# A change to a kernel

A Trainium2 kernel in raw Bass. Each change is traced through the code before it is run; then its result is given, and at the end why.

## The inputs

From the reference program:

~~~python
D_MODEL = 2048
BATCH = 1
SEQ = 512
DEPTH = 2
HEAD_DIM = 64
MIX_WIDTH = D_MODEL // 4
BRANCH_W = MIX_WIDTH // 2
N_HEADS = BRANCH_W // HEAD_DIM
N_IN_PARTS = 8
ROPE_THETA = 10000.0
DIL_PAIRS = ((128, 1), (512, 4), (2048, 16))
DIL_STEPS = 128
MOBA_BLOCK = 256
MOBA_TOPK = 3
DIFF_HEAD_DIM = HEAD_DIM // 2
Q_BLOCK = 128
RMS_EPS = 1e-6
N_ODD = DEPTH // 2
DEPTH_2 = 1
D_MIX = D_MODEL
D_A = D_MIX // 4
D_B = D_MIX // 4
D_C = D_MIX // 4
D_D = D_MIX // 4
GDN_HEAD_DIM = 128
GDN_HEADS = D_A // GDN_HEAD_DIM
GDN_CONV = 4
GDN_CHUNK = 64
GDN_CHUNK_LOG2 = 6
LRU_BLOCKS = 8
LRU_BLOCK_DIM = D_B // LRU_BLOCKS
LRU_CONV = 4
LRU_C = 8.0
SGU_GROUPS = 4
SGU_GROUP_DIM = D_C // SGU_GROUPS
SGU_CHUNK = 128
SCONV_WIDTH = 3
D_FF = (D_MODEL * 11) // 4
FFN_CONV = 3
IN_SIZES = (D_A, D_A, D_A, D_A, GDN_HEADS, GDN_HEADS, D_B, D_B, 2 * D_C, D_D, D_D, D_D)
N_IN = 4 * D_A + 2 * GDN_HEADS + 2 * D_B + 2 * D_C + 3 * D_D
EPS = 1e-6
_drawn_inputs = setup_inputs
def setup_inputs(seed=0):
    out = dict(first_inputs(seed))
    for name, value in second_inputs(seed + 1).items():
        if name != "x":
            out[name + "_2"] = value
    return out
def setup_inputs(seed=0):
    import zlib
    import numpy as np
    out = dict(_drawn_inputs(seed))
    spreads = {}
    factors = {'diff_lam': 3.224,
     'diff_subln_g': 6.403,
     'lru_ba_2': 64.0,
     'lru_bx_2': 33.249,
     'sgu_ln_b_2': 22.615,
     'ffn_conv_b_2': 6.853,
     'lru_conv_b_2': 3.219}
    for name, (base, spread) in spreads.items():
        noise = np.random.default_rng([zlib.crc32(name.encode()), seed]).standard_normal(out[name].shape)
        drawn = base * np.exp(spread * noise) if base else spread * noise
        out[name] = __import__('jax').numpy.asarray(drawn.astype(out[name].dtype))
    for name, factor in factors.items():
        out[name] = (out[name] * factor).astype(out[name].dtype)
    return out
~~~

## The kernel

This version passes the check below. Parts that the changes do not touch are left out, as marked.

~~~python
from contextlib import ExitStack
import numpy as np
import concourse.bass as bass
from concourse import mybir
F32 = mybir.dt.float32
F32R = mybir.dt.float32r
ALU = mybir.AluOpType
ACT = mybir.ActivationFunctionType
AX = mybir.AxisListType.X
P128 = 128
D = 2048
S = 512
# ... lines 13 to 22 left out
U_IN = 16
U_OUT = 4
U_UP, U_DOWN = 8, 4
U_L = [0, U_IN + U_OUT]
# ... lines 27 to 105 left out
        self.eng, self.sem, self.n, self.loop = eng, sem, 0, None
    def link(self, ins):
        ins.then_inc(self.sem, 1)
        self.n += 1
        self.eng.wait_ge(self.sem, self.value())
# ... lines 111 to 123 left out
        self.now, self.streams = 0, ()
    def along(self, *streams):
        self.streams = streams
    def until(self, n):
        while self.now < n:
            yield
# ... lines 130 to 137 left out
def two_blocks_kernel(nc, weights, x_in, params, consts, w_ba, alog_dt, lam_rows, sgu_rows, sgu_wsT,
                      lru_wa, lru_wx, out):
    ctx = ExitStack()
    with ctx:
        sems = {}
        def sem(name):
            if name not in sems:
                sems[name] = ctx.enter_context(nc.semaphore(name))
            return sems[name]
        IN_LAYER_0 = dict(rope_c_landed=48, rotated=8, rot_read=8, roped=8, qk_hi_ready=8, qk_split=8, sc_done=24,
                          sc_read=24, neg_max=4, l_probs=32, normed=8, turned=24, pt_read=24, v_turned=4,
                          v_tok_ready=4, l_o=4, o_read=4, gates=3, y1=4, y1_hi_ready=4, y1_ready=4)
        def since(name, l, n):
            return sem(name), n + (IN_LAYER_0[name] if l else 0)
# ... lines 152 to 154 left out
            def take(self, name, shape, dt=F32):
                size = int(np.prod(shape[1:])) * 4
                at = self.at
                self.at = (at + size + 31) // 32 * 32
                assert self.at <= self.end, (name, self.at, self.end)
                return nc.alloc_sbuf_tensor_at(name, shape, dt, offset=at)
# ... lines 161 to 165 left out
        top.at = (top.at + 511) // 512 * 512
# ... lines 167 to 198 left out
        probs = xl.take("probs", [128, 4, 1280])
# ... lines 200 to 205 left out
        sp_split = nc.alloc_sbuf_tensor_at("sp_split", [128, 2, 1280], F32R, offset=probs_t_at)
# ... lines 207 to 270 left out
        ps = ctx.enter_context(nc.psum_tensor("ps", [128, 8, 512], F32))
# ... lines 272 to 276 left out
        def weight_unit(n):
            for u0 in U_L:
# ... lines 279 to 282 left out
                    return u0 + (2 * half + part if part < 2 else 2 * part + half)
            return n
        ROPED = ((0, 1, 2, 3, 8, 9, 10, 11), (0, 1, 2, 3))
# ... lines 286 to 299 stand in the diff
            return slice(r, r + size)
        def q_tile(l, n):
# ... lines 302 to 313 left out
        F_DECAY, F_KK, F_KQ, F_P, F_INV, F_K, F_Q, F_W, F_U = 1, 2, 3, 4, 5, 14, 15, 16, 17
        C_BETA, C_QN, C_N, C_PT, C_V, C_K, C_Q, C_W, C_U = 1, 2, 3, 4, 8, 10, 11, 12, 13
# ... lines 316 to 321 left out
        def par(name, at=0, n=1):
# ... lines 323 to 350 left out
        Z_OFF = [0, 512, 896, 1152]
        @block.sync
        def _(sp):
# ... lines 354 to 357 left out
            for n in range(2, U_M2):
                sp.wait_ge(w_ready, n + 1)
                sp.dma_start(raw[:, n % 2, :], weights[weight_unit(n)]).then_inc(raw_landed[n % 2], 16)
                for l in range(2):
                    if n in (U_L[l] + 18, U_L[l] + 19):
                        first = 2 * (n - U_L[l] - 18)
                        sp.wait_ge(w_used, U_L[l] + U_IN + 1)
# ... lines 365 to 473 left out
        def _(pe):
# ... lines 475 to 517 left out
            def turn_values(l, br, beat):
                for part in range(2):
                    yield from beat.until(V_AT[l][br] + 2 * part)
                    if part == 0:
                        pe.wait_ge(bank_free, G_L[l] + (3, 6)[br] + 2)
                        if br == 0:
                            pe.wait_ge(root_ready, l + 1)
# ... lines 525 to 531 stand in the diff
                        for c in range(2):
                            at = 256 * (tt % 2) + 128 * c
                            mm = turn(ps[:, 7, at:at + 128], proj[:, 8 * br + 4 + c, PAD + 128 * tt:PAD + 128 * tt + 128])
                    mm.then_inc(sem("v_turned"), 1)
            def scores(l, n, beat):
# ... lines 537 to 539 left out
                for st, blocks in enumerate(S_STEPS):
                    yield from beat.until(PAIR_AT[l][n] + 2 * st)
                    if st == 0:
# ... lines 543 to 545 left out
                    if 6 * n + 2 * st >= 1:
                        pe.wait_ge(*since("sc_read", l, 6 * n + 2 * st))
# ... lines 548 to 555 left out
            def turn_probs(l, h, buf, at, beat):
                for f, blocks in enumerate((((0, 0), (0, 1), (0, 2), (0, 3)), ((1, 1), (1, 2), (1, 3), (3, 3)), ((2, 2), (2, 3)))):
                    yield from beat.until(at + f)
                    if f == 0:
                        pe.wait_ge(*since("normed", l, h + 1))
                    if 3 * h + f >= 1:
                        pe.wait_ge(*since("pt_read", l, 3 * h + f))
                    for c, (kt, i) in enumerate(blocks):
                        mm = turn(ps[:, 6, 128 * c:128 * c + 128], probs[:, buf, Q_OFF[i] + 128 * kt:Q_OFF[i] + 128 * kt + 128])
                    mm.then_inc(sem("turned"), 1)
            def weigh_values(pt, off, v_at):
                for kt in range(4):
                    for m in range(2):
                        mm = pe.matmul(ps[64 * m:64 * m + 64, 7, 128 * kt:512], v_tok[:, kt, v_at + 64 * m:v_at + 64 * m + 64],
                                       pt[m][:, off[kt]:off[kt] + 512 - 128 * kt], start=(kt == 0), stop=(kt == 3))
                return mm
            def pair_values(n, beat):
                at = PAIR_AT[0][n]
                yield from turn_probs(0, 2 * n, (2 * n) % 4, at + 11, beat)
                yield from turn_probs(0, 2 * n + 1, (2 * n + 1) % 4, at + 14, beat)
                yield from beat.until(at + 18)
                pe.wait_ge(*since("pt_read", 0, 6 * n + 6))
                pe.wait_ge(*since("v_tok_ready", 0, 2 * (n // 2) + 2))
                if n >= 1:
                    pe.wait_ge(*since("o_read", 0, n))
# ... lines 581 to 590 stand in the diff
                    pe.wait_ge(sem("oc_root"), 1)
                weigh_values((probs_t[:, 0, :], probs_t[:, 1, :]), K_OFF, 64 * (n - 1)).then_inc(sem("l_o"), 1)
# ... lines 593 to 610 stand in the diff
                        mm = pe.matmul(ps[:, Z_BANKS[st][m], at:at + 512 - 128 * kt],
                                       proj[r, 10 + j, PAD + 128 * kt:PAD + 128 * kt + 128],
                                       proj[r, 8 + j, PAD + 128 * kt:PAD + 512], start=True, stop=True)
                        if (kt, at) == blocks[-1]:
                            mm.then_inc(sem("z_scores"), 1)
            def stick_suffix(h):
                pe.wait_ge(sem("sp_split"), h + 1)
                if h % 2:
                    pe.wait_ge(sem("tail_read"), 4 * h)
                else:
                    pe.wait_ge(sem("z_read"), 4 * h + 8)
                for kt in range(4):
                    at = Z_AT[kt]
                    n = 512 - 128 * kt
                    for k2 in range(kt, 4):
                        o = at % 512 + 128 * (k2 - kt)
                        for part in range(2):
                            mm = pe.matmul(ps[:, 4 + at // 512, o:at % 512 + n], sums_r[:, 0 if k2 == kt else 1, :],
                                           sp_split[:, part, Z_OFF[k2]:Z_OFF[k2] + 512 - 128 * k2],
                                           start=(k2 == kt and part == 0), stop=(k2 == 3 and part == 1))
                    mm.then_inc(sem("tail"), 1)
            def stick_values(j):
# ... lines 633 to 650 stand in the diff
                o = ps[:, OUT_BANKS[j], :]
                pe.matmul(o, w_hi[:, q % 2, w], y_hi(k), start=(k == 0), stop=False)
                pe.matmul(o, w_hi[:, q % 2, w], y_lo(k), start=False, stop=False)
                return pe.matmul(o, w_lo[:, q % 2, w], y_hi(k), start=False, stop=(k == 3))
            def project_out(l, beat):
                pe.wait_ge(w_ready, U_L[l] + U_IN + 3)
# ... lines 657 to 662 left out
                while beat.now < LAST_BEAT:
                    beat.go()
                for q in range(4):
                    u = U_L[l] + U_IN + q
# ... lines 667 to 678 left out
            for l in range(2):
# ... lines 680 to 687 left out
                for s in range(U_IN):
                    project_unit(U_L[l], G_L[l], s // 4, s % 4, 16 * l, opening=(s < 4), beat=beat)
# ... lines 690 to 789 left out
            def delta_rule(beat):
# ... lines 791 to 851 left out
                for i, (b0, use) in enumerate(((6, C_Q), (4, F_Q))):
                    yield from beat.until(121)
                    for j in range(2):
                        pe.wait_ge(read[b0 + j], use - 1)
                    for c in range(8):
                        for j in range(2):
# ... lines 858 to 860 left out
                            if c == 7:
                                mm.then_inc(full[b0 + j], 1)
                for i, (b0, use) in enumerate(((6, C_W), (4, F_W))):
                    yield from beat.until(123)
                    for j in range(2):
                        pe.wait_ge(read[b0 + j], use - 1)
                        pe.wait_ge(read[4 + j], F_INV + 8)
                        pe.wait_ge(sem("k_taken"), 2 * i + j + 1)
                    for c in range(8):
                        for j in range(2):
# ... lines 871 to 873 left out
                            if c == 7:
                                mm.then_inc(full[b0 + j], 1)
                for i, (b0, use) in enumerate(((6, C_U), (4, F_U))):
                    yield from beat.until(125)
                    for c in range(8):
                        if c % 4 == 0:
                            pe.wait_ge(read[b0 + c // 4], use - 1)
# ... lines 881 to 884 left out
                        if c % 4 == 3:
                            mm.then_inc(full[b0 + c // 4], 1)
# ... lines 887 to 1137 left out
        def _(act):
            order = Order(act, act_order)
            A = nc.scalar.activation
            def step_hi(u0, pairs, s):
                slot = (s + 1) % 2
                act.wait_ge(raw_landed[slot], (pairs + ((s + 1) // 2 + 1)) * 16)
                act.wait_ge(w_used, u0 + s + 1)
                A(w_hi[:, slot, :], raw[:, slot, :], ACT.Copy).then_inc(w_hi_ready, 1)
# ... lines 1146 to 1154 left out
            def norm_beside(u0, norm, x, split=None):
                for t in range(KT):
# ... lines 1157 to 1161 left out
                    if t == 7:
                        step_hi(u0, u0 // 2, 0)
                    if t == 11:
                        step_hi(u0, u0 // 2, 1)
                for t in range(KT // 2, KT):
                    square(16 * norm + t, X[:, t, :])
                step_hi(u0, u0 // 2, 2)
                one_over_rms_root(norm)
                step_hi(u0, u0 // 2, 3)
# ... lines 1171 to 1175 left out
            def steps_hi(u0, quads, first=0):
                with act.Fori(first, quads) as i:
                    for s in range(4):
                        step_hi(u0 + 4 * i, u0 // 2 + 2 * i, s)
# ... lines 1180 to 1183 left out
            A(w_hi[:, 0, :], raw[:, 0, :], ACT.Copy).then_inc(w_hi_ready, 1)
            norm_beside(0, 0, None, "g0")
            def round_qk(l, beat):
                for n, t in enumerate(ROPED[l]):
# ... lines 1188 to 1197 left out
                    A(qk_hi[n % 4][:, :], proj[:, t, PAD:], ACT.Copy).then_inc(sem("qk_hi_ready"), 1)
            def take_values(l, br, beat):
                for part in range(2):
                    yield from beat.until(V_AT[l][br] + 2 * part + 1)
                    act.wait_ge(*since("v_turned", l, 2 * br + part + 1))
                    A(v_tok[:, 2 * part:2 * part + 2, :], ps[:, 7, :].rearrange("p (t d) -> p t d", d=256),
                      ACT.Copy).then_inc(sem("v_tok_ready"), 1)
            def exps(l, n, beat):
                for m in range(2):
                    h = 2 * n + m
                    yield from beat.until(PAIR_AT[l][n] + 6 + m)
                    act.wait_ge(*since("neg_max", l, n + 1))
                    for i in range(4):
                        b = probs[:, h % 4, Q_OFF[i]:Q_OFF[i] + 128 * (i + 1)]
                        A(b, b, ACT.Exp, bias=neg_max[:, 4 * h + i:4 * h + i + 1],
                          accum_out=den[:, 4 * h + i:4 * h + i + 1]).then_inc(sem("l_probs"), 1)
            def take_pt(l, h, pt, at, free, beat):
                for f, (a, n) in ((0, (0, 512)), (2, (1024, 256))):
                    yield from beat.until(at + f)
                    if free:
                        act.wait_ge(*since("l_o", l, free))
                    act.wait_ge(*since("turned", l, 3 * h + f + 1))
                    A(probs_t[:, pt, a:a + n], ps[:, 6, 0:n], ACT.Copy).then_inc(sem("pt_read"), 1)
            def pair_values(n, beat):
                at = PAIR_AT[0][n]
                yield from take_pt(0, 2 * n, 0, at + 11, n, beat)
                yield from take_pt(0, 2 * n + 1, 1, at + 14, n, beat)
                yield from beat.until(at + 19)
                act.wait_ge(*since("l_o", 0, n + 1))
# ... lines 1227 to 1239 stand in the diff
                A(squares[:, 0, :], o, ACT.Square).then_inc(sem("oc_sq"), 1)
                yield from beat.until(SQRT_AT[k])
                act.wait_ge(sem("oc_sums"), k + 1)
                A(squares[:, 0, :], ps[:, 7, :], ACT.Sqrt, bias=eps_c, scale=1.0 / HEAD).then_inc(sem("oc_root"), 1)
            def silus(l, br, beat):
                yield from beat.until(GATE_AT[l][br])
# ... lines 1246 to 1256 left out
            def round_y(l, k, beat):
                o, _ = y_tiles(k)
                yield from beat.until(Y_AT[l][k] + 1)
                act.wait_ge(*since("y1", l, k + 1))
                if k % 2 == 0 and (l == 0 or k == 0):
                    act.wait_ge(*since("o_read", l, k + 2))
                elif k == 2:
                    act.wait_ge(sem("z_read"), 16)
                A(y_hi(k), proj[:, o, PAD:], ACT.Copy).then_inc(sem("y1_hi_ready"), 1)
            def lam_exps(beat):
# ... lines 1267 to 1269 left out
                yield from beat.until(45)
                act.wait_ge(*since("roped", 1, 4))
                act.wait_ge(sem("attn_c_landed"), 16 * 7)
# ... lines 1273 to 1288 stand in the diff
                act.wait_ge(sem("sp_ready"), h + 1)
                if h >= 1:
# ... lines 1291 to 1316 stand in the diff
                if l == 1:
                    for s in range(4):
                        step_hi(U_L[l], U_L[l] // 2, s)
# ... lines 1320 to 1322 left out
                beat.now = 32
# ... lines 1324 to 1327 left out
                else:
                    beat.along(lam_exps(beat), round_qk(l, beat), take_values(l, 0, beat),
                               *(diff_values(n, beat) for n in range(4)), *(exps(l, n, beat) for n in range(4)),
# ... lines 1331 to 1338 stand in the diff
                step_hi(U_L[l] + U_IN, (U_L[l] + U_IN) // 2, 0)
                if l == 1:
                    act.wait_ge(sem("gains_ready"), 1)
                for q in range(4):
                    if q:
                        step_hi(U_L[l] + U_IN, (U_L[l] + U_IN) // 2, q)
# ... lines 1345 to 1359 left out
            step_hi(U_LRU, U_LRU // 2, 0)
            one_over_rms_root(2)
            for t in range(KT):
                act.wait_ge(x_ready, 32 + t + 1)
                square(48 + t, X[:, t, :])
                if t in (1, 8, 13):
                    step_hi(U_LRU, U_LRU // 2, 1 + (1, 8, 13).index(t))
            step_hi(U_LRU + 4, U_LRU // 2 + 2, 0)
            one_over_rms_root(3)
            order.link(A(lru_s[:, 0:4], par("lam", 0, 4), ACT.Abs))
            order.link(A(lru_s[:, 0:4], lru_s[:, 0:4], ACT.Exp, scale=-1.0))
            A(lru_s[:, 4:8], lru_s[:, 0:4], ACT.Ln, bias=one_c).then_inc(sem("lam_log"), 1)
            for s in range(1, 4):
                step_hi(U_LRU + 4, U_LRU // 2 + 2, s)
            for n in range(2):
                for s in range(4):
                    step_hi(U_SGU + 4 * n, U_SGU // 2 + 2 * n, s)
# ... lines 1377 to 1395 left out
            for n in range(3):
                for s in range(4):
                    step_hi(U_SC + 4 * n, U_SC // 2 + 2 * n, s)
# ... lines 1399 to 1408 left out
                    if (n, s) == (2, 0):
                        act.wait_ge(sem("mix_c_landed"), 16 * 17)
                        A(ba_hi[:, :], ba_raw, ACT.Copy).then_inc(sem("ba_hi_ready"), 1)
# ... lines 1412 to 1426 left out
            def take_l2_rows():
                for n in range(2):
                    act.wait_ge(sem("l2_sums"), n + 1)
                    A(conv_out[:, 4 * n, :], ps[:, 6 + n, :], ACT.Copy).then_inc(sem("l2_rows"), 1)
# ... lines 1431 to 1440 left out
            def take_n():
                for i in range(2):
                    act.wait_ge(full[6 + i], C_N)
                    A(n_pow[:, i, :], ps[:, 6 + i, :], ACT.Copy).then_inc(read[6 + i], 1)
            def take_powers(it):
                for i in range(2):
# ... lines 1447 to 1449 left out
                    A(n_pow[:, i, :], ps[:, 4 + i, :], ACT.Copy).then_inc(read[4 + i], 1)
                    if it < 4:
                        A(nt_pow[:, i, :], ps[:, 6 + i, :], ACT.Copy).then_inc(read[6 + i], 1)
            def take_w_and_u():
                for i, (b0, use) in enumerate(((6, C_W), (4, F_W))):
                    for j in range(2):
                        act.wait_ge(full[b0 + j], use)
                        A(w_t[:, 2 * i + j, :], ps[:, b0 + j, :], ACT.Copy).then_inc(read[b0 + j], 1)
                for i, (b0, use) in enumerate(((6, C_U), (4, F_U))):
                    for half in range(2):
                        act.wait_ge(full[b0 + half], use)
                        A(proj[:, V_T + i + 2 * half, PAD:], ps[:, b0 + half, :], ACT.Copy).then_inc(read[b0 + half], 1)
            def gates():
# ... lines 1463 to 1467 left out
                order.link(A(exp_g, g_tmp, ACT.Abs))
# ... lines 1469 to 1513 left out
            def round_y2(tiles):
                for t in tiles:
                    A(h_hi[:, t, :], Y[:, t, :], ACT.Copy).then_inc(h_hi_ready, 1)
            round_y2(range(8, 10))
            act.wait_ge(sem("attn_zeroed"), 1)
            for j in range(2):
                r = slice(64 * j, 64 * j + 64)
                A(attn_z[r, 2 * j:2 * j + 2, :], attn_t[r, :, :], ACT.Copy).then_inc(sem("attn_spread"), 1)
# ... lines 1522 to 1524 left out
            def take_o(tt):
                act.wait_ge(sem("o_done"), 8 * tt + 8)
                A(gdn_o[:, :, 128 * tt:128 * tt + 128], ps[:, 3 if tt % 2 else 7, :].rearrange("p (h n) -> p h n", h=4),
                  ACT.Copy).then_inc(sem("o_taken"), 1)
# ... lines 1529 to 1555 left out
            A(w_hi_ahead[:, :], raw[:, 1, :], ACT.Copy).then_inc(w_hi_ready, 1)
# ... lines 1557 to 1571 left out
            def round_values(seg, b, par_):
                act.wait_ge(sem("f_gated"), seg * 2 + (b + 1))
                A(f_hi[:, par_, 2 * b:2 * b + 2, :], f_val[:, :, :], ACT.Copy).then_inc(sem("f_hi_ready"), 1)
# ... lines 1575 to 1579 left out
            for t in range(KT):
# ... lines 1581 to 1584 left out
                if t == 11:
                    act.wait_ge(raw_landed[1], ((U_FFN + 3) // 2 + 1) * 16)
                    A(w_hi[:, 1, :], raw[:, 1, :], ACT.Copy).then_inc(w_hi_ready, 1)
# ... lines 1588 to 1596 left out
            step_hi(U_FFN, U_FFN // 2, 5)
            act.wait_ge(sem("f_gates"), 1)
            A(f_gate[:, :, :], f_gate[:, :, :], ACT.Gelu_apprx_tanh).then_inc(sem("f_gelu"), 1)
            step_hi(U_FFN, U_FFN // 2, 6)
            round_values(0, 0, 0)
            step_hi(U_FFN, U_FFN // 2, 7)
# ... lines 1603 to 1610 left out
            def step_hi_end(n):
# ... lines 1612 to 1614 left out
                A(w_hi_end[:, slot, :], raw[:, slot, :], ACT.Copy).then_inc(w_hi_ready, 1)
# ... lines 1616 to 1618 left out
            step_hi(N_UNITS - 4, (N_UNITS - 4) // 2, 0)
# ... lines 1620 to 1634 left out
        def _(dve):
            order = Order(dve, dve_order)
            V = nc.vector
            def step_lo(u0, s):
                slot = (s + 1) % 2
                dve.wait_ge(w_hi_ready, u0 + s + 2)
                V.tensor_tensor(w_lo[:, slot, :], raw[:, slot, :], w_hi[:, slot, :].bitcast(F32),
                                ALU.subtract).then_inc(w_ready, 1)
# ... lines 1643 to 1661 left out
            for t in range(KT):
                low_part(t, t, par("g0", t))
                if t in (7, 11):
                    step_lo(0, t // 4 - 1)
# ... lines 1666 to 1684 left out
            def mask_scores(l, n, beat):
                mask, scale = (n // 2, HEAD ** -0.5) if l == 0 else (1, 32 ** -0.5)
                for st, blocks in enumerate(S_STEPS):
                    yield from beat.until(PAIR_AT[l][n] + 2 * st + 1)
                    if st == 0 and n == 0:
# ... lines 1690 to 1693 left out
                    if st == 0 and n >= 2:
                        dve.wait_ge(*since("turned", l, (6, 3)[l] * (n - 1)))
                    for m in range(2):
                        h = 2 * n + m
                        dve.wait_ge(*since("sc_done", l, 6 * n + 2 * st + m + 1))
                        for i, at in blocks:
                            ins = V.tensor_tensor_reduce(
                                out=probs[:, h % 4, Q_OFF[i]:Q_OFF[i] + 128 * (i + 1)], in0=ps[:, 4 + m, at:at + 128 * (i + 1)],
# ... lines 1702 to 1707 left out
            def take_pt(l, h, pt, at, free, beat):
                yield from beat.until(at + 1)
                if free:
                    dve.wait_ge(*since("l_o", l, free))
                dve.wait_ge(*since("turned", l, 3 * h + 2))
                V.tensor_copy(probs_t[:, pt, 512:1024], ps[:, 6, :]).then_inc(sem("pt_read"), 1)
            def normalise(n, m, beat):
                h = 2 * n + m
                yield from beat.until(PAIR_AT[0][n] + 8 + 2 * m)
                dve.wait_ge(*since("l_probs", 0, 4 * h + 4))
                order.link(V.reciprocal(rden[:, 4 * h:4 * h + 4], den[:, 4 * h:4 * h + 4]))
                for i in range(4):
                    b = probs[:, h % 4, Q_OFF[i]:Q_OFF[i] + 128 * (i + 1)]
                    ins = V.tensor_scalar(b, b, rden[:, 4 * h + i:4 * h + i + 1], None, ALU.mult)
                ins.then_inc(sem("normed"), 1)
                yield from take_pt(0, h, m, PAIR_AT[0][n] + 11 + 3 * m, n, beat)
            def combine(n, beat):
                yield from beat.until(PAIR_AT[1][n] + 9)
# ... lines 1726 to 1729 left out
                b0 = 2 * (n % 2)
                for i in range(4):
                    b = slice(Q_OFF[i], Q_OFF[i] + 128 * (i + 1))
# ... lines 1733 to 1745 stand in the diff
                dve.wait_ge(sem("attn_c_landed"), 16 * 7)
                for k in range(2):
                    V.tensor_tensor_reduce(out=lam_prod, in0=lam_sb[:, 64 * k:64 * k + 32],
# ... lines 1749 to 1757 left out
            def norm_diff(k, beat):
                o = proj[:, y_tiles(k)[0], PAD:]
                yield from beat.until(DIFF_AT[k])
                dve.wait_ge(sem("oc_root"), k + 1)
# ... lines 1762 to 1765 left out
            def finish_y(l, k, beat):
                o, g = y_tiles(k)
                yield from beat.until(Y_AT[l][k])
                dve.wait_ge(*since("gates", l, max(k, 1)))
                dve.wait_ge(*since("o_read", l, k + 1))
# ... lines 1771 to 1773 left out
                yield from beat.until(Y_AT[l][k] + 1)
                dve.wait_ge(*since("y1_hi_ready", l, k + 1))
                if k % 2:
                    dve.wait_ge(*since("y1_ready", l, k))
# ... lines 1778 to 1795 stand in the diff
                for kt in range(4):
                    b = L[:, Z_OFF[kt]:Z_OFF[kt] + 128]
                    ins = V.tensor_tensor(b, b, attn_c[:, 2, :], ALU.mult)
# ... lines 1799 to 1808 stand in the diff
                    dve.wait_ge(sem("tail"), 4 * h + min(kt + 1, 2) + 2 * (kt >= 2))
                    V.tensor_tensor(z[:, Z_OFF[kt]:Z_OFF[kt] + n], z[:, Z_OFF[kt]:Z_OFF[kt] + n],
# ... lines 1811 to 1813 left out
                for kt in range(4):
                    b = z[:, Z_OFF[kt]:Z_OFF[kt] + 128]
                    ins = V.tensor_tensor(b, b, attn_c[:, 3, :], ALU.add)
                ins.then_inc(sem("log_a"), 1)
            def stick(j, beat):
                c, h = STICK_AT[j], 2 * j
# ... lines 1820 to 1836 stand in the diff
                    dve.wait_ge(w_used, U_L[l] + 2 * place + 1 + 2)
                    for j in range(2):
                        ins = V.tensor_tensor(proj[:, 2 * PARTS[place] + j, PAD:PAD + S], ps[:, 2 * (place % 2) + j, :],
                                              rstd[:, :], ALU.mult)
                        if place == 7 and j == 0:
                            ins.then_inc(sem("gate_tiles"), 1)
                    ins.then_inc(bank_free, 1)
                step_lo(U_L[l], 2)
                one_over_root(l)
                dve.wait_ge(w_used, U_L[l] + 2 + 1 + 1)
# ... lines 1847 to 1849 left out
                step_lo(U_L[l], 3)
                take(1)
                beat = Beats()
                beat.now = 32
# ... lines 1854 to 1856 left out
                else:
                    beat.along(lam_value(beat), rope(l, beat), low_qk(l, beat), *(combine(n, beat) for n in range(4)),
# ... lines 1859 to 1868 stand in the diff
                    beat.go()
                step_lo(U_L[l] + U_IN, 0)
                gain = ("g1", "pre_mix")[l]
                for q in range(4):
                    if q:
                        step_lo(U_L[l] + U_IN, q)
                    for j in range(4):
# ... lines 1876 to 1878 left out
                        else:
                            dve.wait_ge(w_used, U_L[l] + U_IN + q + 1 + 1)
# ... lines 1881 to 1885 left out
                step_lo(U_L[l] + U_IN + U_OUT, 0)
                if l == 0:
                    step_lo(U_L[1], 1)
# ... lines 1889 to 1923 left out
            def step(u, s, tile0):
                step_lo(u, s)
# ... lines 1926 to 1932 left out
            for t in range(KT):
                V.scalar_tensor_tensor(out=X[:, t, :], in0=X[:, t, :], scalar=par("final", t), in1=rstd[:, :],
                                       op0=ALU.mult, op1=ALU.mult).then_inc(x_ready, 1)
                if t in (3, 9, 14):
                    step_lo(U_LRU, 1 + (3, 9, 14).index(t))
            step_lo(U_LRU + 4, 0)
# ... lines 1939 to 1955 left out
            step_lo(U_LRU + 4, 1)
            take_lru(5, 4, 4)
            step_lo(U_LRU + 4, 2)
            step_lo(U_LRU + 4, 3)
# ... lines 1960 to 2151 left out
            def take_k(i):
                b0, use = ((6, C_K), (4, F_K))[i]
                for half in range(2):
                    dve.wait_ge(full[b0], use)
                    dve.wait_ge(full[b0 + 1], use)
# ... lines 2157 to 2159 left out
                    V.tensor_tensor(b128(proj[:, KEY_T + i + 2 * half, PAD:]), b128(ps[:, b0 + half, :]), bc(kgs[:, cols], 128), ALU.mult)\
                     .then_inc(read[b0 + half], 1)
            def scale_q(i):
                b0, use = ((6, C_Q), (4, F_Q))[i]
                for j in range(2):
                    dve.wait_ge(full[b0 + j], use)
                    q = proj[:, Q_T + i:Q_T + i + 3:2, PAD:].rearrange("p f (c n) -> p f c n", n=128)[:, :, :, 64 * j:64 * j + 64]
                    V.tensor_tensor(q, q, ps[:, b0 + j, :].rearrange("p (f c n) -> p f c n", f=2, n=64), ALU.mult)\
                     .then_inc(read[b0 + j], 1)
# ... lines 2169 to 2526 left out
~~~

## The check

Each version is built for the chip and then run in the instruction-level simulator with its race detector on. The run must end, and the outputs must be finite and agree with the reference within bounds. A version can fail by a data race, a semaphore race, a deadlock, NaN or inf, wrong values, a read of memory that it has not written, or a refusal by the build. The simulator fills memory that was never written with NaN and refuses most reads of bytes that still belong to an earlier tile.

## Change 1, to the kernel above

~~~diff
--- before.py
+++ after.py
@@ -286,14 +286,21 @@
         S_STEPS = (((3, 0),), ((2, 0), (0, 384)), ((1, 0),))
         Z_AT = (0, 512, 1024, 1280)
         Z_STEPS = (((0, 0),), ((1, 0), (3, 384)), ((2, 0),))
-        Z_BANKS = ((4, 5), (6, 4), (5, 6))
+        def z_of(h):
+            return probs[:, 2 * (h % 2) + h // 2, :]
+        def log_of(h):
+            return probs[:, 2 * (h % 2) + 1 - h // 2, :]
+        Z_BANKS = ((4, 5), (4, 5), (6, 4))
         ROPE_AT = (34, 36, 38, 40, 82, 84, 86, 88)
-        V_AT = ((52, 99), (52, 99))
-        PAIR_AT = ((46, 58, 93, 105), (46, 55, 64, 73))
-        STICK_AT = (85, 104)
-        NORM_AT, SQRT_AT, DIFF_AT = (74, 92), (75, 97), (79, 110)
-        GATE_AT = ((114, 128), (117, 128))
-        Y_AT = ((116, 118, 128, 128), (123, 124, 128, 128))
+        V_AT = ((52, 99), (52, 100))
+        PAIR_AT = ((46, 61, 93, 108), (46, 55, 64, 73))
+        STICK_AT = (84, 103)
+        NORM_AT, SQRT_AT, DIFF_AT = (74, 108), (75, 109), (79, 111)
+        GATE_AT = ((114, 128), (118, 128))
+        Y_AT = ((116, 118, 128, 128), (124, 125, 128, 128))
+        HI_AT = ((32, 40, 48, 58, 64, 73, 80, 88, 96, 105, 112, 120), (32, 40, 48, 56, 64, 72, 80, 88, 96, 104, 114, 120))
+        LO_AT = ((33, 45, 52, 60, 67, 75, 82, 92, 99, 106, 114, 121), (33, 45, 52, 59, 68, 77, 81, 92, 99, 105, 118, 121))
+        TAKE_AT = ((48, 64, 80, 96, 112), (48, 70, 80, 96, 112))
         LAST_BEAT = 150
         def qk_rows(l, n, m):
             r, size = (64 * m, 64) if l == 0 else (64 * (n % 2) + 32 * m, 32)
@@ -525,7 +532,7 @@
                         elif l == 0:
                             pe.wait_ge(*since("o_read", l, 2))
                         else:
-                            pe.wait_ge(sem("oc_root"), 2)
+                            pe.wait_ge(*since("o_read", l, 2))
                     else:
                         pe.wait_ge(*since("v_tok_ready", l, 2 * br + 1))
                     for tt in (2 * part, 2 * part + 1):
@@ -581,10 +588,10 @@
                 weigh_values((probs_t[:, 0, :], probs_t[:, 1, :]), K_OFF, 128 * (n % 2)).then_inc(sem("l_o"), 1)
             def diff_values(n, beat):
                 at = PAIR_AT[1][n]
-                yield from turn_probs(1, n, 2 * (n % 2), at + 11, beat)
+                yield from turn_probs(1, n, (0, 2, 0, 3)[n], at + 12, beat)
                 if n % 2 == 0:
                     return
-                yield from beat.until(at + 16)
+                yield from beat.until(at + 17)
                 pe.wait_ge(*since("pt_read", 1, 3 * n + 3))
                 pe.wait_ge(*since("v_tok_ready", 1, 2))
                 if n == 3:
@@ -593,18 +600,20 @@
             def norm_sums(k, beat):
                 yield from beat.until(NORM_AT[k])
                 pe.wait_ge(sem("oc_sq"), k + 1)
+                if k == 1:
+                    pe.wait_ge(*since("o_read", 1, 3))
                 pe.matmul(ps[:, 7, :], attn_c[:, 0, :], squares[:, 0, :], start=True, stop=True).then_inc(sem("oc_sums"), 1)
             def stick_scores(j, st):
                 blocks = Z_STEPS[st]
                 if (j, st) == (0, 0):
                     pe.wait_ge(bank_free, G_L[1] + 5 + 2)
                     pe.wait_ge(*since("sc_read", 1, 24))
-                elif (j, st) == (0, 1):
+                elif (j, st) == (0, 2):
                     pe.wait_ge(*since("pt_read", 1, 12))
                 elif st == 0:
                     pe.wait_ge(sem("tail_read"), 8)
                 if st:
-                    pe.wait_ge(sem("z_read"), 8 * j + (1, 4)[st - 1])
+                    pe.wait_ge(sem("z_read"), 8 * j + (2, 4)[st - 1])
                 for kt, at in blocks:
                     for m in range(2):
                         r = slice(64 * m, 64 * m + 64)
@@ -633,18 +642,18 @@
                 pe.wait_ge(sem("stick_a"), 2 * j + 2)
                 pe.wait_ge(*since("v_tok_ready", 1, 4))
                 if j == 1:
-                    pe.wait_ge(*since("o_read", 1, 3))
-                weigh_values((probs[:, 0, :], probs[:, 2, :]), Z_OFF, 128 * j).then_inc(sem("stick_o"), 1)
+                    pe.wait_ge(sem("oc_root"), 2)
+                weigh_values((z_of(2 * j), z_of(2 * j + 1)), Z_OFF, 128 * j).then_inc(sem("stick_o"), 1)
             def stick(j, beat):
                 c, h = STICK_AT[j], 2 * j
                 for st in range(3):
                     yield from beat.until(c + 2 * st)
                     stick_scores(j, st)
-                yield from beat.until(c + 14)
+                yield from beat.until(c + 15)
                 stick_suffix(h)
-                yield from beat.until(c + 17)
+                yield from beat.until(c + 18)
                 stick_suffix(h + 1)
-                yield from beat.until(c + 21)
+                yield from beat.until(c + 22)
                 stick_values(j)
             def out_mm(q, j, k):
                 w = slice(k * 512 + j * 128, k * 512 + j * 128 + 128)
@@ -1227,13 +1236,15 @@
                 A(proj[:, y_tiles(n)[0], PAD:], ps[:, 7, :], ACT.Copy).then_inc(sem("o_read"), 1)
             def diff_values(n, beat):
                 at, k = PAIR_AT[1][n], n // 2
-                yield from take_pt(1, n, n % 2, at + 11, k, beat)
+                yield from take_pt(1, n, n % 2, at + 12, k, beat)
                 if n % 2 == 0:
                     return
                 o = proj[:, y_tiles(k)[0], PAD:]
-                yield from beat.until(at + 17)
+                yield from beat.until(at + 18)
                 act.wait_ge(*since("l_o", 1, k + 1))
                 A(o, ps[:, 7, :], ACT.Copy).then_inc(sem("o_read"), 1)
+                if k == 1:
+                    yield from beat.until(SQRT_AT[1] - 9)
                 act.wait_ge(*since("o_read", 1, k + 1))
                 if k == 1:
                     act.wait_ge(sem("oc_normed"), 1)
@@ -1273,16 +1284,15 @@
                 A(sums_r[:, 0, :], attn_c[:, 1, :], ACT.Copy)
                 A(sums_r[:, 1, :], ones, ACT.Copy)
             def stick_log1p(h, part):
-                z, L = probs[:, 2 * (h % 2), :], probs[:, 2 * (h % 2) + 1, :]
+                L = log_of(h)
                 if part == 0:
-                    act.wait_ge(sem("z_read"), 8 * (h // 2) + 7 + h % 2)
-                    order.link(A(L, z, ACT.Abs))
+                    act.wait_ge(sem("z_abs"), h + 1)
                     A(L, L, ACT.Exp, scale=-1.0).then_inc(sem("exp_abs"), 1)
                 else:
                     act.wait_ge(sem("exp_abs"), h + 1)
                     A(L, L, ACT.Ln, bias=one_c).then_inc(sem("log1p"), 1)
             def stick_exp(h):
-                z = probs[:, 2 * (h % 2), :]
+                z = z_of(h)
                 act.wait_ge(sem("log_a"), h + 1)
                 A(z, z, ACT.Exp).then_inc(sem("stick_a"), 1)
             def round_sp(h):
@@ -1291,26 +1301,25 @@
                     act.wait_ge(sem("tail"), 4 * h)
                 else:
                     act.wait_ge(*since("l_o", 1, 2))
-                A(sp_split[:, 0, :], probs[:, 2 * (h % 2) + 1, :], ACT.Copy).then_inc(sem("sp_hi_ready"), 1)
+                A(sp_split[:, 0, :], log_of(h), ACT.Copy).then_inc(sem("sp_hi_ready"), 1)
             def stick(j, beat):
                 c, h = STICK_AT[j], 2 * j
-                yield from beat.until(c + 6)
+                yield from beat.until(c + 7)
                 stick_log1p(h, 0)
-                yield from beat.until(c + 7)
                 stick_log1p(h + 1, 0)
                 yield from beat.until(c + 9)
                 stick_log1p(h, 1)
                 yield from beat.until(c + 10)
                 stick_log1p(h + 1, 1)
-                yield from beat.until(c + 11)
+                yield from beat.until(c + 13)
                 round_sp(h)
-                yield from beat.until(c + 15)
+                yield from beat.until(c + 16)
                 round_sp(h + 1)
-                yield from beat.until(c + 16)
+                yield from beat.until(c + 17)
                 stick_exp(h)
-                yield from beat.until(c + 19)
+                yield from beat.until(c + 20)
                 stick_exp(h + 1)
-                yield from beat.until(c + 22)
+                yield from beat.until(c + 23)
                 act.wait_ge(sem("stick_o"), j + 1)
                 A(proj[:, y_tiles(2 + j)[0], PAD:], ps[:, 7, :], ACT.Copy).then_inc(sem("o_read"), 1)
             for l in range(2):
@@ -1331,8 +1340,9 @@
                                take_values(l, 1, beat), stick(0, beat), stick(1, beat),
                                silus(l, 0, beat), silus(l, 1, beat), *(round_y(l, k, beat) for k in range(4)))
                 for s in range(4, U_IN):
-                    step_hi(U_L[l], U_L[l] // 2, s)
                     for _ in range(8):
+                        if beat.now == HI_AT[l][s - 4]:
+                            step_hi(U_L[l], U_L[l] // 2, s)
                         beat.go()
                 while beat.now < LAST_BEAT:
                     beat.go()
@@ -1733,13 +1743,14 @@
                     ins = V.tensor_scalar(probs[:, b0, b], probs[:, b0, b],
                                           rden[:, 8 * n + i:8 * n + i + 1], None, ALU.mult)
                 order.link(ins)
+                yield from beat.until(PAIR_AT[1][n] + 11)
                 for i in range(4):
                     b = slice(Q_OFF[i], Q_OFF[i] + 128 * (i + 1))
-                    ins = V.scalar_tensor_tensor(out=probs[:, b0, b], in0=probs[:, b0 + 1, b],
+                    ins = V.scalar_tensor_tensor(out=probs[:, (0, 2, 0, 3)[n], b], in0=probs[:, b0 + 1, b],
                                                  scalar=rden[:, 8 * n + 4 + i:8 * n + 5 + i],
                                                  in1=probs[:, b0, b], op0=ALU.mult, op1=ALU.add)
                 ins.then_inc(sem("normed"), 1)
-                yield from take_pt(1, n, n % 2, PAIR_AT[1][n] + 11, n // 2, beat)
+                yield from take_pt(1, n, n % 2, PAIR_AT[1][n] + 12, n // 2, beat)
             def lam_value(beat):
                 lambda_init = 0.8 - 0.6 * float(np.exp(-0.3))
                 yield from beat.until(32)
@@ -1778,18 +1789,27 @@
                 V.tensor_tensor(y_lo(k), proj[:, o, PAD:], y_hi(k).bitcast(F32),
                                 ALU.subtract).then_inc(sem("y1_ready"), 1)
             def stick_z(j, st):
-                if (j, st) == (0, 0):
-                    dve.wait_ge(*since("turned", 1, 12))
-                elif st == 0:
-                    dve.wait_ge(sem("stick_o"), j)
+                if j == 1 and st == 0:
+                    dve.wait_ge(sem("sp_split"), 2)
                 for m in range(2):
+                    if (j, st) == (0, 0):
+                        dve.wait_ge(*(since("normed", 1, 4) if m else since("turned", 1, 9)))
                     dve.wait_ge(sem("z_scores"), 6 * j + 2 * st + m + 1)
                     for kt, at in Z_STEPS[st]:
                         n = 512 - 128 * kt
-                        V.tensor_scalar(probs[:, 2 * m, Z_OFF[kt]:Z_OFF[kt] + n], ps[:, Z_BANKS[st][m], at:at + n],
+                        V.tensor_scalar(z_of(2 * j + m)[:, Z_OFF[kt]:Z_OFF[kt] + n], ps[:, Z_BANKS[st][m], at:at + n],
                                         HEAD ** -0.5, None, ALU.mult).then_inc(sem("z_read"), 1)
+            def stick_abs(h):
+                z = z_of(h)
+                dve.wait_ge(sem("z_read"), 8 * (h // 2) + 7 + h % 2)
+                if h < 2:
+                    dve.wait_ge(*since("turned", 1, 12))
+                else:
+                    dve.wait_ge(sem("stick_o"), 1)
+                V.scalar_tensor_tensor(out=log_of(h), in0=z, scalar=-1.0, in1=z, op0=ALU.mult,
+                                       op1=ALU.max).then_inc(sem("z_abs"), 1)
             def stick_sp(h):
-                z, L = probs[:, 2 * (h % 2), :], probs[:, 2 * (h % 2) + 1, :]
+                z, L = z_of(h), log_of(h)
                 dve.wait_ge(sem("log1p"), h + 1)
                 dve.wait_ge(sem("z_read"), 8 * (h // 2) + 7 + h % 2)
                 order.link(V.scalar_tensor_tensor(out=L, in0=z, scalar=0.0, in1=L, op0=ALU.max, op1=ALU.add))
@@ -1799,10 +1819,10 @@
                 ins.then_inc(sem("sp_ready"), 1)
             def stick_low(h):
                 dve.wait_ge(sem("sp_hi_ready"), h + 1)
-                V.tensor_tensor(sp_split[:, 1, :], probs[:, 2 * (h % 2) + 1, :], sp_split[:, 0, :].bitcast(F32),
+                V.tensor_tensor(sp_split[:, 1, :], log_of(h), sp_split[:, 0, :].bitcast(F32),
                                 ALU.subtract).then_inc(sem("sp_split"), 1)
             def stick_log(h):
-                z = probs[:, 2 * (h % 2), :]
+                z = z_of(h)
                 for kt in range(4):
                     at = Z_AT[kt]
                     n = 512 - 128 * kt
@@ -1820,17 +1840,20 @@
                 for st in range(3):
                     yield from beat.until(c + 2 * st + 1)
                     stick_z(j, st)
+                yield from beat.until(c + 6)
+                stick_abs(h)
+                stick_abs(h + 1)
                 yield from beat.until(c + 10)
                 stick_sp(h)
                 yield from beat.until(c + 11)
                 stick_sp(h + 1)
-                yield from beat.until(c + 12)
+                yield from beat.until(c + 14)
                 stick_low(h)
-                yield from beat.until(c + 15)
+                yield from beat.until(c + 16)
                 stick_log(h)
-                yield from beat.until(c + 16)
+                yield from beat.until(c + 17)
                 stick_low(h + 1)
-                yield from beat.until(c + 18)
+                yield from beat.until(c + 19)
                 stick_log(h + 1)
             for l in range(2):
                 def take(place):
@@ -1859,10 +1882,11 @@
                                *(mask_scores(l, n, beat) for n in range(4)), norm_diff(0, beat), norm_diff(1, beat),
                                stick(0, beat), stick(1, beat), *(finish_y(l, k, beat) for k in range(4)))
                 for s in range(4, U_IN):
-                    if s % 2 == 0 and s > 4:
-                        take(s // 2 - 1)
-                    step_lo(U_L[l], s)
                     for _ in range(8):
+                        if s % 2 == 0 and s > 4 and beat.now == TAKE_AT[l][s // 2 - 3]:
+                            take(s // 2 - 1)
+                        if beat.now == LO_AT[l][s - 4]:
+                            step_lo(U_L[l], s)
                         beat.go()
                 take(7)
                 while beat.now < LAST_BEAT:
~~~

### Trace

1. Hunks in order.
 - Tables: adds `z_of`, `log_of`; changes `Z_BANKS`, `V_AT`, `PAIR_AT`, `STICK_AT`, `NORM_AT`/`SQRT_AT`/`DIFF_AT`, `GATE_AT`, `Y_AT`; adds `HI_AT`, `LO_AT`, `TAKE_AT`.
 - PE `turn_values`: layer 1 waits `o_read` 2, not `oc_root` 2 (bank 7).
 - PE `diff_values`: buffers (0,2,0,3), one beat later.
 - PE `norm_sums`: extra wait on `o_read` 3 (bank 7). `stick_scores`: `pt_read` wait moves to st 2, `z_read` wait 1 becomes 2 (banks 4, 5, 6). `stick_values`: waits `oc_root` 2 and reads `z_of`.
 - ACT `diff_values`: the second Square is delayed. ACT stick: Abs leaves, `z_abs` enters, slices are renamed, beats move.
 - ACT and DVE weight steps and `take` go by tables.
 - DVE `combine` writes buffer 3 for n=3; `stick_z` has new waits; `stick_abs` is new; names and beats move.

2. Buffers. `z_of` gives 0, 2, 1, 3 for h=0..3; `log_of` gives 1, 3, 0, 2. So pair j=0 has z in 0, 2 and logs in 1, 3; pair j=1 swaps them. Each h has distinct z and log buffers.

3. Does `combine` n=3 damage its input? b0=2, in0 is buffer 3, in1 is buffer 2, out is buffer 3 on the same slice, an element-by-element in-place update. PE reads buffer 3 for n=3 after `normed` 4; the indices on both engines agree. Buffer 2 is last read by that op.

4. First z writes. `stick_z(0,0)` m=0 writes buffer 0 after `turned` 9, which covers n=2, the last turn from buffer 0. m=1 writes buffer 2 after `normed` 4, and `turned` 9 already covers n=1's turn. `normed` 4 is issued on the same DVE queue at 73+11=84, before beat 85, so the self-wait can be met.

5. `stick_abs(0/1)` writes 1 and 3. `turned` 12 covers PE's turn of buffer 3, and implies `normed` 3, so `combine` n=2 has read buffer 1. Its z input is complete: `z_read` goes 1, 2 (st 0), 3–4 and 5–6 (st 1), 7, 8 (st 2); h=0 waits 7, h=1 waits 8. max(-z, z) is |z|, with both inputs in SBUF at one start partition, so the operands are legal. `z_abs` is waited for at h+1 and has one incrementing engine.

6. Pair j=1. `stick_z(1,0)` writes 1 and 3, the old logs. `sp_split` 2 follows `sp_hi_ready` 2, hence both `round_sp` and both `stick_low` have read. `stick_abs(2/3)` writes 0 and 2, the old z, after `stick_o` 1, the end of PE's reading. Waits there are `z_read` 15 and 16, which match 8+7 and 8+8.

7. Score banks. st 0 writes 4, 5; st 1 writes 4, 5 after `z_read` 8j+2, both read. st 2 writes 6 (m=0) and 4 (m=1) after 8j+4, when st 1's m=0 blocks have left bank 4; DVE may still read bank 5, which PE leaves alone. The Trainium skill's PSUM page makes any two engines on one bank and quadrant a collision, so bank 6 matters: for j=0 `pt_read` 12 retires all reads of the turned probabilities; for j=1, `tail_read` 8 retires the tails in 4, 5 and 6. Suffix sums wait `z_read` 8 or 16 first. Row tiles m=0 and m=1 never share a bank within a step, and reuse of bank 4 by m=1 comes after the m=0 data was read.

8. Bank 7 in layer 1, in PE order. From beat 72 on: values n=1 (72) after `v_tok_ready` 2, `norm_sums(0)` (74) after `oc_sq` 1, itself after `o_read` 1; n=3 (90) after `oc_root` 1; value turns (100, 102) after `o_read` 2 and `v_tok_ready` 3; `stick_values(0)` (106) after `v_tok_ready` 4; `norm_sums(1)` (108) after `o_read` 3; `stick_values(1)` (125) after `oc_root` 2. Every earlier ACT reader is covered. Is the dropped `oc_root` 2 at the turns missed? No: the second norm now runs after them. `v_tok` is overwritten only after `o_read` 2, thus after `l_o` 2.

9. `squares`: the second Square waits `oc_normed` 1; Sqrt at 109 waits `oc_sums` 2, so PE has read it; `norm_diff(1)` at 111 waits `oc_root` 2.

10. Deadlock, j=0 by beat: PE 84/86/88; DVE z 85/87/89, abs 90; ACT Exp 91, Ln 93/94; DVE sp 94/95; ACT round 97; DVE low 98; PE suffix 99; ACT round(1) 100; DVE log 100; low(1) 101; ACT exp 101; PE suffix 102; DVE log(1) 103; ACT exp 104; PE values 106; ACT copy 107. Each wait's producer is no later. `pt_read` 12 comes at ACT 87, before PE 88.

11. j=1: PE 103 waits `tail_read` 8 from DVE 103, which needs PE's tail of 102. z 104/106/108; abs 109 needs PE 106; Exp 110; Ln 112/113; sp 113/114; round 116; low 117; suffix 118; log 119; round(3) 119; low(3) 120; suffix 121; log 122; exp 123; values 125. `norm_sums(1)` at 108 needs ACT 107 and Square 100. No cycle.

12. Can a table entry be skipped? Unit s has beats 32+8(s-4) through +7. HI layer 0: 58 for s=7 (56–63), 73 for s=9, 105 for s=13; layer 1: 114 for s=14 (112–119). LO: 45, 77, 118, 121 lie inside. `TAKE_AT` 70 serves s=8 (64–71). The remaining entries fit too, and each LO follows its HI and precedes the next unit. The body of `go` is left out; one beat per call is what the 8-trip window implies.

13. `take(3)` moved from 64 to 70. PE place 5 needs those banks at 80. `G_L` is left out; the old stick at 85, with `take(5)` at 96, already had to be satisfied by `take(4)` at 80, which still precedes 84. The value turn moves from 99 to 100, after `take(5)` at 96.

14. Layer 0 pairs at 61 and 108: n=1 turns 72–77, values 79, copy 80, before the value turn at 99. n=3: `turned` 12 by 77 before mask 109; take at 119 after `l_o` 3 at 111; values 126, copy 127, before `finish_y` at 128. Layer 1 gates at 118 precede Y at 124; the diff norm at 111 does too.

15. Weighing: no fault found. The riskiest new access is `stick_abs(2)` over buffer 0, which PE may still be reading; `dve.wait_ge(sem("stick_o"), 1)` closes it. Next is bank 4 reuse in st 2, closed by `z_read` 8j+4. Left-out lines (`go`, `G_L`, aliases of `y_hi`) leave some doubt. The forecast is a pass.

Verdict before the run: it passes the check (chance of passing: 87 in 100).

### Result

The version passed the check. It also gave the right result on a Trainium2 chip.

## Why change 1 passed

A near version deadlocked:

~~~text
DeadlockException: Deadlock detected!
simulate(): machine quiescent with 42 timeline(s) still parked — deadlock:
  core 0 I-11017: parked on SemWait { wait: SyncWait { sync_type: semaphore, id: 170, ant_name: Some("stick_o"), wait_mode: sem_ge_imm, wait_value: Some(1), wait_reg: None }, receive_overhead_ns: 8 }
  core 0 I-12779: parked on SemWait { wait: SyncWait { sync_type: semaphore, id: 170, ant_name: Some("stick_o"), wait_mode: sem_ge_imm, wait_value: Some(1), wait_reg: None }, receive_overhead_ns: 11 }
[cut]
~~~

From that version to this one (the hunks that bear on the fault; 4 others are left out):

~~~diff
--- before.py
+++ after.py
@@ -287,4 +287,8 @@
         Z_AT = (0, 512, 1024, 1280)
         Z_STEPS = (((0, 0),), ((1, 0), (3, 384)), ((2, 0),))
+        def z_of(h):
+            return probs[:, 2 * (h % 2) + h // 2, :]
+        def log_of(h):
+            return probs[:, 2 * (h % 2) + 1 - h // 2, :]
         Z_BANKS = ((4, 5), (4, 5), (6, 4))
         ROPE_AT = (34, 36, 38, 40, 82, 84, 86, 88)
@@ -640,5 +644,5 @@
                 if j == 1:
                     pe.wait_ge(sem("oc_root"), 2)
-                weigh_values((probs[:, 0, :], probs[:, 2, :]), Z_OFF, 128 * j).then_inc(sem("stick_o"), 1)
+                weigh_values((z_of(2 * j), z_of(2 * j + 1)), Z_OFF, 128 * j).then_inc(sem("stick_o"), 1)
             def stick(j, beat):
                 c, h = STICK_AT[j], 2 * j
@@ -1787,5 +1791,5 @@
             def stick_z(j, st):
                 if j == 1 and st == 0:
-                    dve.wait_ge(sem("stick_o"), 1)
+                    dve.wait_ge(sem("sp_split"), 2)
                 for m in range(2):
                     if (j, st) == (0, 0):
@@ -1794,17 +1798,17 @@
                     for kt, at in Z_STEPS[st]:
                         n = 512 - 128 * kt
-                        V.tensor_scalar(probs[:, 2 * m, Z_OFF[kt]:Z_OFF[kt] + n], ps[:, Z_BANKS[st][m], at:at + n],
+                        V.tensor_scalar(z_of(2 * j + m)[:, Z_OFF[kt]:Z_OFF[kt] + n], ps[:, Z_BANKS[st][m], at:at + n],
                                         HEAD ** -0.5, None, ALU.mult).then_inc(sem("z_read"), 1)
             def stick_abs(h):
-                z = probs[:, 2 * (h % 2), :]
+                z = z_of(h)
                 dve.wait_ge(sem("z_read"), 8 * (h // 2) + 7 + h % 2)
                 if h < 2:
                     dve.wait_ge(*since("turned", 1, 12))
                 else:
-                    dve.wait_ge(sem("sp_split"), 2)
-                V.scalar_tensor_tensor(out=probs[:, 2 * (h % 2) + 1, :], in0=z, scalar=-1.0, in1=z, op0=ALU.mult,
+                    dve.wait_ge(sem("stick_o"), 1)
+                V.scalar_tensor_tensor(out=log_of(h), in0=z, scalar=-1.0, in1=z, op0=ALU.mult,
                                        op1=ALU.max).then_inc(sem("z_abs"), 1)
             def stick_sp(h):
-                z, L = probs[:, 2 * (h % 2), :], probs[:, 2 * (h % 2) + 1, :]
+                z, L = z_of(h), log_of(h)
                 dve.wait_ge(sem("log1p"), h + 1)
                 dve.wait_ge(sem("z_read"), 8 * (h // 2) + 7 + h % 2)
~~~

The easiest place to break is the overlap of the two `stick` pairs. With `STICK_AT = (84, 103)`, PE issues `stick_scores(1, 1)` at beat 105 and `stick_values(0)` at 106. The former waits `z_read` 8 + 2 = 10, which DVE's `stick_z(1, 0)` supplies at 104.

In the near version that step began with `dve.wait_ge(sem("stick_o"), 1)`. PE stood at 105 waiting for DVE, DVE for `stick_o`, and only PE's 106 raises `stick_o`. The message shows two instructions parked on `stick_o` at 1. They are likely DVE's wait and ACT's copy of the values; PE's own wait is not among the lines shown. The old wait was needed because z was written again into buffers 0 and 2, which `stick_values(0)` reads.

Here `z_of(2)` and `z_of(3)` are buffers 1 and 3, so the step waits `dve.wait_ge(sem("sp_split"), 2)`, which `stick_low(1)` raised at 101. Buffers 0 and 2 are overwritten by `stick_abs` at 109, behind `stick_o` 1, when PE's 106 is no longer behind any DVE work of that beat. The rule comes from the code: on in-order queues a wait must not need work queued behind something that waits for the waiter.

The trace in hindsight. Steps 6 and 11 decided it: the former closes the first writes to buffers 1 and 3 by `sp_split` 2, the latter sets z at 104, values at 106 and abs at 109. Step 11 does not write out PE's wait for `z_read` 10 at 105, the edge that closed the near version's cycle, though its beats exclude it. Step 13 rests on left-out `G_L`, and step 12 on the left-out body of `go`; the pass settles both doubts for the simulator, and the chip gave the right result.

To carry over. When two software-pipelined passes overlap on in-order queues, check each buffer-reuse wait against the producer's earlier queued waits. Swapping buffer roles can move that wait behind the work which the producer needs first.
